# A change to a kernel

A Trainium2 kernel in raw Bass. Each change is traced through the code before it is run; then its result is given, and at the end why.

## The inputs

From the reference program:

~~~python
D_MODEL = 1024
BATCH = 1
SEQ = 256
DEPTH = 2
GRID_W = 64
CTX_LEN = 256
N_MIXERS = 2
EXPAND = 2
D_INNER = EXPAND * D_MODEL
HG_HEAD_DIM = 128
HG_HEADS = D_INNER // HG_HEAD_DIM
HG_CHUNK = 32
N_HG_LAYERS = (DEPTH + 1) // 2
MLA_NOPE_DIM = 128
MLA_ROPE_DIM = 64
MLA_V_DIM = 128
MLA_HEADS = D_INNER // MLA_V_DIM
MLA_Q_RANK = D_MODEL // 4
MLA_KV_RANK = D_MODEL // 8
MLA_SCALE = (MLA_NOPE_DIM + MLA_ROPE_DIM) ** -0.5
N_MLA_LAYERS = DEPTH // 2
ROPE_THETA = 10000.0
ROPE_AXIS_DIM = MLA_ROPE_DIM // 2
Q_BLOCK = 128
NORM_EPS = 1e-6
N_Q_HEADS = 8
N_KV_HEADS = 2
HEAD_DIM = 64
Q_PER_KV = N_Q_HEADS // N_KV_HEADS
ATTN_WIDTH = N_Q_HEADS * HEAD_DIM
KV_WIDTH = N_KV_HEADS * HEAD_DIM
WINDOW = 128
BLOCK = 128
ROPE_BASE = 10000.0
POOL_GROUPS = 4
POOL_GROUP_DIM = 64
POOL_WIDTH = POOL_GROUPS * POOL_GROUP_DIM
POOL_WINDOWS = (2, 4, 8, 16)
FOURIER_GROUPS = 4
FOURIER_GROUP_DIM = 64
FOURIER_WIDTH = FOURIER_GROUPS * FOURIER_GROUP_DIM
N_BRANCHES = 3
D_FF = 2816
def setup_inputs(seed=0):
    out = dict(first_inputs(seed))
    for name, value in second_inputs(seed + 1).items():
        if name != "x":
            out[name + "_2"] = value
    return out
def setup_inputs(seed=0):
    import zlib
    import numpy as np
    out = dict(_drawn_inputs(seed))
    spreads = {}
    factors = {'mla_qa_norm': 2.774,
     'ctx_2': 4.292,
     'norm_mix_2': 8.0,
     'norm_ffn_2': 8.0,
     'attn_sink_2': 8.0,
     'pool_scale_2': 8.0}
    for name, (base, spread) in spreads.items():
        noise = np.random.default_rng([zlib.crc32(name.encode()), seed]).standard_normal(out[name].shape)
        drawn = base * np.exp(spread * noise) if base else spread * noise
        out[name] = __import__('jax').numpy.asarray(drawn.astype(out[name].dtype))
    for name, factor in factors.items():
        out[name] = (out[name] * factor).astype(out[name].dtype)
    return out
~~~

## The kernel

This version passes the check below. Parts that the changes do not touch are left out, as marked.

~~~python
import concourse.bass as bass
from concourse import mybir
from contextlib import ExitStack, contextmanager
import numpy as np
D = 1024
KT = D // 128
CTX = 256
LAT = 256
T = CTX + LAT
NG = T // 128
EPS = 1e-6
HG_HEADS = 16
PAIRS = HG_HEADS // 2
# ... lines 14 to 17 left out
QB_W = 192
# ... lines 19 to 24 left out
def wait_apart(eng, sem, value):
    if not isinstance(value, int):
        reg = eng.to_reg(value)
        eng.wait_ge(sem, 1)
        eng.wait_ge(sem, reg)
        return
    eng.wait_ge(sem, value)
def raised(n):
    return n + 1
class Steps:
    def __init__(self, eng, sem):
        self.eng, self.sem, self.n = eng, sem, 0
    def mark(self, ins):
        self.n = self.n + 1
        ins.then_inc(self.sem, 1)
    def settle(self):
        self.eng.wait_ge(self.sem, self.n)
# ... lines 42 to 56 left out
class Ring:
    WORDS = 12288
    def __init__(self, mem, loaded, used):
        self.mem, self.loaded, self.used = mem, loaded, used
        self.stages, self.count, self.loads = {}, 0, [0] * len(loaded)
        self.last = []
    def stage(self, name, slots, words, turns, parts):
        need = []
        for j in range(slots):
            lo, hi = j * words, (j + 1) * words
            need.append(max([n + 1 for a, b, s, n in self.last if (a < hi and lo < b) or s == j], default=0))
        self.stages[name] = dict(slots=slots, words=words, turns=turns, parts=parts, first=self.count,
                                 loads=list(self.loads), need=need)
        for j in range(slots):
            self.last.append((j * words, (j + 1) * words, j, self.count + slots * (turns - 1) + j))
            self.loads[j] += 16 * parts[j] * turns
        self.count += slots * turns
        if slots * words > self.WORDS:
            raise ValueError("the slots do not fit")
    def slot(self, name, j):
        w = self.stages[name]["words"]
        return self.mem[:, j * w:(j + 1) * w]
    def wait_loaded(self, eng, name, j, turn):
        s = self.stages[name]
# ... lines 81 to 97 stand in the diff
    V, S, PE = nc.vector, nc.scalar, nc.tensor
    ctx = ExitStack()
    with ctx:
        def sb(name, words, dt=F32):
            return ctx.enter_context(nc.sbuf_tensor(name, [128, words], dt))[:, :]
        def sem(name):
            return ctx.enter_context(nc.semaphore(name))
        ps = ctx.enter_context(nc.psum_tensor("ps", [128, 8, 512], F32))[:, :, :]
        STAT = 7
        def view(ap, *dims, at=0):
            return bass.AP(ap.tensor, ap.offset + at, [list(ap.ap[0])] + [list(d) for d in dims])
        xT = sb("xT", KT * T).rearrange("p (k t) -> p k t", k=KT)
        hT = sb("hT", KT * T).rearrange("p (k t) -> p k t", k=KT)
        ring_mem = sb("ring_mem", Ring.WORDS)
        ident = sb("ident", 128)
        ones = {n: sb(f"ones{n}", 128) for n in (1024, 256, 128)}
        VEC = 520
        vecs = sb("vecs", VEC)
        COND, PRE, POST, MIX, FFN, FINAL, OG, QAG, KVG, PSC, ADAB, MODB, CONV = (
            0, 32, 48, 64, 80, 96, 104, 105, 107, 108, 112, 160, 256)
        sil = sb("sil", 32)
        mod_a = [sb(f"mod_a{i}", 48).rearrange("p (m c) -> p m c", c=2) for i in range(2)]
        mod_b = [sb(f"mod_b{i}", 96).rearrange("p (m c) -> p m c", c=2) for i in range(2)]
        coef = sb("coef", 16).rearrange("p (m c) -> p m c", c=2)
# ... lines 122 to 134 left out
        at = Place()
        x_in = at(4 * D).rearrange("p (g d) -> p g d", g=4)
        v_in = [at(128) for _ in range(6)]
        at = Place()
# ... lines 139 to 155 left out
        at = Place()
# ... lines 157 to 171 left out
        at = Place()
# ... lines 173 to 197 left out
        ctx2_in = view(pooled, (D, 2), (1, D))
        at = Place()
        hid = at(FT * T).rearrange("p (f t) -> p f t", f=FT)
# ... lines 201 to 207 stand in the diff
        vec_turned, vec_ready, x_turned, x_copied = sem("vec_turned"), sem("vec_ready"), sem("x_turned"), sem("x_copied")
        sig_c, sil_ready = sem("sig_c"), sem("sil_ready")
        mod_summed, mod_ready = sem("mod_summed"), sem("mod_ready")
        squared, stat_summed, root_ready, normed, h_ready = (
            sem("squared"), sem("stat_summed"), sem("root_ready"), sem("normed"), sem("h_ready"))
        proj_full, act_freed, dve_freed, sig_ready = sem("proj_full"), sem("act_freed"), sem("dve_freed"), sem("sig_ready")
        unpacked, moved, lv_full, lv_free, merged = (
            sem("unpacked"), sem("moved"), sem("lv_full"), sem("lv_free"), sem("merged"))
        kt_full, kt_free, st_full, st_ready, o_full, o_squared, ms_full, rt_ready, o_ready = (
            sem("kt_full"), sem("kt_free"), sem("st_full"), sem("st_ready"), sem("o_full"), sem("o_squared"),
            sem("ms_full"), sem("rt_ready"), sem("o_ready"))
        y_kept, x_added = sem("y_kept"), sem("x_added")
        mp_full, mp_act_kept, mp_dve_kept, rot_full, z_signed, z_kept = (
            sem("mp_full"), sem("mp_act_kept"), sem("mp_dve_kept"), sem("rot_full"), sem("z_signed"), sem("z_kept"))
        s_full, s_max, s_exp, p_ready, pt_full, pt_kept, pv_full, pv_kept = (
            sem("s_full"), sem("s_max"), sem("s_exp"), sem("p_ready"), sem("pt_full"), sem("pt_kept"), sem("pv_full"),
            sem("pv_kept"))
        in_full, in_act_kept, in_dve_kept, qj_ready, k_turned = (
            sem("in_full"), sem("in_act_kept"), sem("in_dve_kept"), sem("qj_ready"), sem("k_turned"))
        br_full, br_act_kept, br_dve_kept = sem("br_full"), sem("br_act_kept"), sem("br_dve_kept")
        mg_full, gates_ready, mg_read, y_ready, out_full = (
            sem("mg_full"), sem("gates_ready"), sem("mg_read"), sem("y_ready"), sem("out_full"))
# ... lines 230 to 250 stand in the diff
        sq_base = {name: sum(k for _, k in NORMS[:n]) for n, (name, _) in enumerate(NORMS)}
        HNORMS = [("hg_pre", 2), ("mla_pre", 2), ("mix0", 2), ("ffn0", 2), ("mix1", 2), ("ffn1", 1)]
        h_no = {name: n for n, (name, _) in enumerate(HNORMS)}
        h_base = {name: 8 * sum(p for _, p in HNORMS[:n]) for n, (name, _) in enumerate(HNORMS)}
        h_end = {name: h_base[name] + 8 * p for name, p in HNORMS}
        def norm_scalar(act, name, src, sq, n):
            k_n = dict(NORMS)[name]
            for k in range(k_n):
                S.activation(sq(k), src(k), ACT.Square).then_inc(squared, 1)
# ... lines 260 to 262 left out
            S.activation(root[:, 0:n], ps[:, STAT, 0:n], ACT.Sqrt, bias=eps).then_inc(root_ready, 1)
# ... lines 264 to 276 left out
        def normed_vector(name, src, c0, c1):
            for k in range(8):
                V.tensor_tensor(hT[:, k, c0:c1], src(k), rstd[:, 0:c1 - c0], ALU.mult).then_inc(normed, 1)
        def modulate_scalar(act, name, shift, halves):
            for k in range(8):
                act.wait_ge(normed, sq_base[name] + k + 1)
                for c in halves:
                    cols = slice(c * 256, c * 256 + 256)
                    S.activation(hT[:, k, cols], hT[:, k, cols], ACT.Identity, scale=coef[:, k, c:c + 1],
                                 bias=shift[:, k, c:c + 1]).then_inc(h_ready, 1)
# ... lines 287 to 303 left out
        wk = {n: w[n].rearrange("l (k p) n -> l p k n", p=128) for n in
              ("ada_w", "hg_w_in", "hg_w_out", "mla_w_in", "mla_w_qb", "mla_w_kvb", "mla_w_out", "w_mod_2", "w_in_2",
               "w_br_pool_2", "w_br_four_2", "w_out_2", "w_up_2", "w_down_2")}
        def strip(name, j, k):
            return ring.slot(name, j).rearrange("p (k n) -> p k n", k=k)
        HG_ORDER = (2, 3, 0, 4, 1)
        @block.sync
# ... lines 311 to 321 stand in the diff
                       (strip("mla_a", 1, 8)[:, :, 192:256], mw[:, :, 384:448])])
            ring.fill(sp, "mla_z", lambda j, t: [(strip("mla_z", j, 8), mw[:, :, bass.ds(t * 1024 + j * 256 + 448, 256)])])
            def mla_b(j, t):
                nope = ring.slot("mla_b", j)[:, 0:512].rearrange("p (k h c) -> p k h c", k=2, h=2)
                rope = ring.slot("mla_b", j)[:, 512:768].rearrange("p (k h c) -> p k h c", k=2, h=2)
                pair = t * 2 + j
                out_ = []
                for k in range(2):
                    src = wk["mla_w_qb"][0][:, k, bass.ds(pair * (2 * QB_W), 2 * QB_W)].rearrange("p (h c) -> p h c", h=2)
                    out_ += [(nope[:, k], src[:, :, 0:128]), (rope[:, k], src[:, :, 128:192])]
                return out_ + [(ring.slot("mla_b", j)[:, 768:1280], wk["mla_w_kvb"][0][:, 0, bass.ds(pair * (2 * KVB_W), 2 * KVB_W)])]
# ... lines 333 to 339 stand in the diff
                        return [(s, wk["w_in_2"][l][:, :, j * 256:j * 256 + 256])]
                    s = s.rearrange("p k (n h c) -> p k n h c", n=2, h=2)
                    return [(s[:, :, n, h, :], wk["w_in_2"][l][:, :, 256 + h * 256 + j * 128 - 128 + n * 64:][:, :, 0:64])
                            for n in range(2) for h in range(2)]
                ring.fill(sp, f"in{l}", w_in)
                def merge(j, t):
                    if j < 3:
                        return [(strip(f"merge{l}", j, 8), wk["w_in_2"][l][:, :, bass.ds(t * 256 + (1280 + j * 1024), 256)])]
                    s = strip(f"merge{l}", 3, 8)
                    cols = bass.ds(t * 256, 256)
                    a = w["w_br_attn_2"][l].rearrange("(h j p) n -> h p j n", h=2, p=64)
                    return [(s[0:64, 0:4, :], a[0][:, :, cols]), (s[64:128, 0:4, :], a[1][:, :, cols]),
                            (s[:, 4:6, :], wk["w_br_pool_2"][l][:, :, cols]), (s[:, 6:8, :], wk["w_br_four_2"][l][:, :, cols])]
                ring.fill(sp, f"merge{l}", merge)
                ring.fill(sp, f"out{l}", lambda j, t: [(strip(f"out{l}", j, 8), wk["w_out_2"][l][:, :, j * 256:j * 256 + 256])])
                ring.fill(sp, f"up{l}", lambda j, t: [
                    (strip(f"up{l}", j, 8)[:, :, 0:128], wk["w_up_2"][l][:, :, bass.ds((t * 2 + j) * 128, 128)]),
                    (strip(f"up{l}", j, 8)[:, :, 128:256], wk["w_up_2"][l][:, :, bass.ds((t * 2 + j) * 128 + D_FF, 128)])])
                ring.fill(sp, f"down{l}", lambda j, t: [(strip(f"down{l}", j, FT), wk["w_down_2"][l][:, :, bass.ds(t * 512 + j * 128, 128)])])
            for g in range(4):
# ... lines 360 to 382 stand in the diff
                ring.wait_loaded(pe, "hg_in", j, i)
            n = i * 10 + idx
            first_turn = isinstance(i, int) and i == 0
            if idx in (0, 1):
                if not first_turn:
                    pe.wait_ge(act_freed, i * 6 - 1 + idx)
            elif idx in (2, 3):
                pe.wait_ge(act_freed, i * 6 + idx - 1)
            elif idx in (4, 5):
                pe.wait_ge(act_freed, i * 6 + idx - 1)
            else:
                pe.wait_ge(dve_freed, i * 4 + idx - 5)
            bank = ps[:, idx % 2, :]
# ... lines 396 to 401 stand in the diff
                    return
                mm.then_inc(proj_full, 1)
            else:
                for g in range(2):
                    tok = (2 * m + g) * 128
                    for k in range(8):
                        mm = PE.matmul(bank[:, g * 256:g * 256 + 256], hT[:, k, tok:tok + 128], wj[:, k, :],
# ... lines 409 to 413 left out
        def wait_projected(eng, i, idx):
            if idx % 2:
                eng.wait_ge(strips_used, ring.stages["hg_in"]["first"] + i * 5 + (idx + 1) // 2)
            else:
                eng.wait_ge(proj_full, i * 5 + idx // 2 + 1)
        LV = (3, 4)
        KTB = (2, 5)
        STB = (3, 4, 2)
        OB = (6, 7)
        MSB = (5, 3)
        CHAIN = ((1, 0, 3), (0, 1, 2))
        def hg_scores_tensor(pe, i, term):
# ... lines 426 to 431 left out
            for b in range(2):
                if term:
                    pe.wait_ge(lv_free, i * 16 + 2 * term + b - 1)
                for u in range(4 * b, 4 * b + 4):
                    dst = ps[:, LV[b], (u % 4) * 128:(u % 4) * 128 + 128]
# ... lines 437 to 456 left out
        def hg_states_tensor(pe, i):
# ... lines 458 to 460 left out
            for s in range(3):
# ... lines 462 to 464 left out
                        mm = PE.matmul(ps[:, STB[s], (hd * 2 + d) * 128:(hd * 2 + d) * 128 + 128],
                                       kTw[:, 1 - d, hd * 4 + g, :], v_w[:, g, hd * 128:hd * 128 + 128], start=True, stop=True)
# ... lines 467 to 472 stand in the diff
                    dst = ps[:, OB[hd], g * 128:g * 128 + 128]
                    parts = [(v_w[:, g, hd * 128:hd * 128 + 128], A_w[:, u, :])]
# ... lines 475 to 498 left out
        def outer_tensor(pe, name, src, n, kts, freed, freed_base):
            def turn(t, reused):
                for j in range(4):
# ... lines 502 to 504 left out
                    wj = strip(name, j, kts)
# ... lines 506 to 509 left out
            with pe.Fori(1, ring.stages[name]["turns"]) as t:
                turn(t, True)
        def wait_strip(eng, name, j, t):
            s = ring.stages[name]
            eng.wait_ge(strips_used, t * s["slots"] + (s["first"] + j + 1))
        def mla_in_tensor(pe):
            ring.wait_loaded(pe, "mla_a", 0, 0)
# ... lines 517 to 522 stand in the diff
            ring.wait_loaded(pe, "mla_a", 1, 0)
            wj = strip("mla_a", 1, 8)
            for m in range(2):
                for k in range(8):
                    mm = PE.matmul(ps[:, 1 + m, :], wj[:, k, m * 128:m * 128 + 128], hT[:, k, :], start=k == 0, stop=k == 7)
            strip_used(mm)
            with pe.Fori(0, 2) as t:
                for j in range(4):
                    ring.wait_loaded(pe, "mla_z", j, t)
                    pe.wait_ge(z_kept, raised(t * 4 + j))
                    wj = strip("mla_z", j, 8)
# ... lines 534 to 592 left out
        def base(l):
            return dict(combo=32 + 32 * l, pv=8 + 16 * l, rot=9 + 5 * l, qj=1 + 5 * l, pvk=8 + 4 * l,
                        full=5 * l, act=5 * l, dve=3 + 5 * l, br=12 * l, brd=6 * l, bract=4 * l)
        def in_tensor(pe, l):
            b = base(l)
            c0 = CTX * l
            n, groups = T - c0, range(2 * l, NG)
            name = f"in{l}"
# ... lines 601 to 606 stand in the diff
                for k in range(8):
                    mm = PE.matmul(ps[:, 1, g * 128:g * 128 + 128], hT[:, k, g * 128:g * 128 + 128], wj[:, k, 128:256],
                                   start=k == 0, stop=k == 7)
            strip_used(mm)
            ring.wait_loaded(pe, name, 1, 0)
            for j in range(4):
                if j == 2:
                    ring.wait_loaded(pe, name, 2, 0)
                wj = strip(name, 1 + j // 2, 8)
# ... lines 616 to 622 left out
            for s, first_bank in ((3, 6), (4, 0)):
# ... lines 624 to 627 left out
                wj = strip(name, s, 8)
# ... lines 629 to 712 left out
        def merge_tensor(pe, l):
# ... lines 714 to 717 left out
            with pe.Fori(0, 4) as t:
                for m in range(2):
                    for j in range(3):
# ... lines 721 to 724 left out
                        wj = strip(name, j, 8)
# ... lines 726 to 731 left out
                    wj = strip(name, 3, 8)
# ... lines 733 to 744 left out
        def out_tensor(pe, l):
            n, c0 = T - CTX * l, CTX * l
            pe.wait_ge(y_ready, raised(8 * l + 8))
            for j in range(4):
                ring.wait_loaded(pe, f"out{l}", j, 0)
                wj = strip(f"out{l}", j, 8)
# ... lines 751 to 757 left out
        def up_tensor(pe, l):
            n, c0 = T - CTX * l, CTX * l
            name = f"up{l}"
            def turn(t, reused):
                for j in range(2):
                    ring.wait_loaded(pe, name, j, t)
                    if reused:
                        pe.wait_ge(conv_ready, t * 2 + (j - 1 + FT * l))
# ... lines 766 to 771 stand in the diff
            turn(0, False)
            with pe.Fori(1, FT // 2) as t:
                turn(t, True)
        XB = dict(hg_out=0, mla_out=8, out0=16, down0=24, out1=32, down1=40)
        @block.tensor
        def _(pe):
# ... lines 778 to 780 left out
            for n, rows in enumerate(VROWS):
                bank, col = (6, at_) if n < 5 else (7, 0)
                mm = PE.transpose(ps[:, bank, col:col + rows], v_in[n][0:rows, :], ident[0:rows, 0:rows])
# ... lines 784 to 786 left out
            for k in range(KT):
                if k >= 4:
                    pe.wait_ge(x_copied, k - 3)
                for g in range(NG):
# ... lines 791 to 813 stand in the diff
            pe.wait_ge(ctx2_loaded, 16)
            for k in range(KT):
# ... lines 816 to 819 left out
                    mm.then_inc(x_turned, 1)
            outer_tensor(pe, "mla_out", lambda k: ozm[:, k, :], LAT, 16, y_kept, 8)
            pe.wait_ge(x_copied, KT + 4)
# ... lines 823 to 838 stand in the diff
            norm_tensor(pe, "final", lambda k: hT[:, k, 0:LAT], ones[1024], LAT)
            pe.wait_ge(h_ready, FINAL_READY)
# ... lines 841 to 846 left out
        def hg_project_scalar(act, i, idx):
# ... lines 848 to 850 left out
            first_turn = isinstance(i, int) and i == 0
# ... lines 852 to 871 left out
        def hg_mean_scalar(act, i):
# ... lines 873 to 875 left out
            for hd in range(2):
                act.wait_ge(ms_full, i * 2 + hd + 1)
                S.activation(hg_root[hd], ps[:, MSB[hd], :], ACT.Sqrt, bias=eps).then_inc(rt_ready, 1)
        hg_root = (root, rstd)
        def y_scalar(act, name, n, base_):
            with act.Fori(0, 2) as t:
                for j in range(4):
                    wait_strip(act, name, j, t)
                    S.activation(view(hT, (1, n), at=t * (4 * T) + j * T), ps[:, j, 0:n], ACT.Copy).then_inc(y_kept, 1)
# ... lines 885 to 921 left out
        def attend_scalar(act, l):
# ... lines 923 to 926 left out
            with act.Fori(0, 4) as j:
                def exp(c):
# ... lines 929 to 933 left out
                    S.activation(stb[:, c % 4, 3:4], sink[:, bass.ds(j + (l * 8 + h2 * 4), 1)], ACT.Exp,
                                 bias=stb[:, c % 4, 1:2]).then_inc(s_exp, 1)
# ... lines 936 to 952 left out
                S.activation(view(brT, (1, T - CTX * l), at=j * T + CTX * l), ps[:, 7, CTX * l:T], ACT.Copy).then_inc(pv_kept, 1)
        def branches_scalar(act, l):
            b = base(l)
            ns = 2 - l
            for gp in range(2):
                act.wait_ge(br_full, b["br"] + 2 + 2 * ns + gp + 1)
                S.activation(brT[:, 4 + gp, l * 256:T], ps[:, gp, l * 256:T], ACT.Identity,
                             scale=vecs[:, PSC + 2 * l + gp:PSC + 2 * l + gp + 1]).then_inc(br_act_kept, 1)
# ... lines 961 to 989 left out
        def _(act):
            for rows, src in VSRC:
                tile_, r0, r1 = rows
                act.dma_start(v_in[tile_][r0:r1, :], src).then_inc(vec_loaded, 16)
            act.dma_start(sink, bass.AP(w["attn_sink_2"].tensor, 0, [[0, 128], [1, 16]])).then_inc(vec_loaded, 16)
            act.wait_ge(vec_ready, 1)
            S.activation(sil, vecs[:, 0:32], ACT.Sigmoid).then_inc(sig_c, 1)
# ... lines 997 to 1014 left out
            act.wait_ge(x_added, 8)
# ... lines 1016 to 1021 left out
            for l in range(2):
                n, c0 = T - CTX * l, CTX * l
                act.wait_ge(x_added, 16 + 16 * l)
# ... lines 1025 to 1031 left out
                act.wait_ge(x_added, 24 + 16 * l)
# ... lines 1033 to 1035 left out
            act.wait_ge(x_added, 48)
            norm_scalar(act, "final", lambda k: xT[:, k, CTX:T], lambda k: hT[:, k, 0:LAT], LAT)
            for k in range(8):
                act.wait_ge(normed, sq_base["final"] + k + 1)
                S.activation(hT[:, k, 0:LAT], hT[:, k, 0:LAT], ACT.Identity, scale=vecs[:, FINAL + k:FINAL + k + 1]).then_inc(h_ready, 1)
# ... lines 1041 to 1049 left out
        def hg_scores_vector(dve, st, i, term):
            for b in range(2):
                wait_apart(dve, lv_full, i * 16 + 2 * term + b + 1)
                dst = A_w[:, 4 * b:4 * b + 4, :]
                src = ps[:, LV[b], :].rearrange("p (u t) -> p u t", u=4)
                if term == 0:
                    V.tensor_copy(dst, src).then_inc(lv_free, 1)
                else:
                    mask = view(masks_i, (0, 4), (1, 128), at=(term - 1) * 128)
                    V.copy_predicated(dst, mask, src).then_inc(lv_free, 1)
# ... lines 1060 to 1066 left out
            V.tensor_tensor(comb(Kw, h), comb(Kw, h), view(Tw, (2 * h, n), (-PC - h, 2), (0, h), at=PC + h), ALU.mult).then_inc(merged, 1)
# ... lines 1068 to 1070 left out
        def hg_states_vector(dve, st, i):
            for s in range(3):
                dve.wait_ge(st_full, i * 3 + s + 1)
                for hd in range(2):
                    for d in range(2):
                        src = ps[:, STB[s], (hd * 2 + d) * 128:(hd * 2 + d) * 128 + 128]
                        dst = St[:, d, hd, s, :]
                        if s == 0:
                            ins = V.tensor_copy(dst, src)
                        else:
                            tot = Tw[:, d * PC + (hd * 4 + CHAIN[d][s]) * 128:][:, 0:1]
                            ins = V.scalar_tensor_tensor(dst, St[:, d, hd, s - 1, :], tot, src, ALU.mult, ALU.add)
                if s < 2:
                    st.link(ins)
                else:
                    ins.then_inc(st_ready, 1)
        def hg_gate_vector(dve, i, idx):
            m = idx % 2
            first_turn = isinstance(i, int) and i == 0
# ... lines 1090 to 1095 left out
            else:
                V.tensor_tensor(view(oz, (1, T), at=(i * 2 + m) * T), bank, sg[:, m, :], ALU.mult).then_inc(dve_freed, 1)
        def hg_read_vector(dve, st, i):
            for hd in range(2):
# ... lines 1100 to 1103 left out
                V.scalar_tensor_tensor(zs, o_tmp[:, hd, :], vecs[:, OG:OG + 1], hg_root[hd], ALU.mult, ALU.mult).then_inc(o_ready, 1)
        def post_vector(dve, st, name, gate, gain, c0, n):
# ... lines 1106 to 1109 left out
            for k in range(8):
                dve.wait_ge(normed, sq_base[name] + k + 1)
                for s in range(n // 256):
                    c = s + c0 // 256
                    cols = slice(c0 + s * 256, c0 + s * 256 + 256)
# ... lines 1115 to 1125 stand in the diff
            return V.tensor_tensor(dst, dst, tmp, ALU.add)
        def mla_vector(dve, st):
            wait_strip(dve, "mla_a", 0, 0)
# ... lines 1129 to 1132 left out
            with dve.Fori(0, 2) as t:
# ... lines 1134 to 1142 left out
            V.scalar_tensor_tensor(kva, kva, vecs[:, KVG:KVG + 1], rstd, ALU.mult, ALU.mult).then_inc(normed, 1)
# ... lines 1144 to 1182 left out
        def attend_vector(dve, st, l):
# ... lines 1184 to 1188 left out
            with st.loop(0, 4, 1 + 4 * nc_) as j:
# ... lines 1190 to 1195 left out
                V.tensor_tensor(qj[:, CTX:T], qj[:, CTX:T], q_rot, ALU.add).then_inc(qj_ready, 1)
# ... lines 1197 to 1236 left out
        def merge_vector(dve, st, l):
            n, c0 = T - CTX * l, CTX * l
            with st.loop(0, 4, 2) as t:
                for m in range(2):
                    M = t * 2 + m
                    dve.wait_ge(y_ready, raised(M + 8 * l))
                    for j in range(3):
                        dve.wait_ge(gates_ready, raised(M * 3 + (24 * l + j + 1)))
                        wait_merge(dve, l, t, m, 3 + j)
                        ins = V.tensor_tensor(brg[:, j, 0:n], ps[:, 3 + j, 0:n], gts[:, j, 0:n], ALU.mult)
                    ins.then_inc(mg_read, 1)
                    dve.wait_ge(mg_read, raised(M + (8 * l + 1)))
                    st.link(V.tensor_tensor(brg[:, 0, 0:n], brg[:, 0, 0:n], brg[:, 1, 0:n], ALU.add))
                    V.tensor_tensor(view(yT, (1, n), at=M * T + c0), brg[:, 0, 0:n], brg[:, 2, 0:n], ALU.add).then_inc(y_ready, 1)
        def add_gated(k, bank, gate, l):
            for c in range(l, 2):
                cols = view(xT, (1, 256), at=k * T + c * 256)
                ins = V.scalar_tensor_tensor(cols, ps[:, bank, (c - l) * 256:(c - l) * 256 + 256],
                                             gate(k, c), cols, ALU.mult, ALU.add)
            ins.then_inc(x_added, 1)
# ... lines 1257 to 1265 left out
        def up_vector(dve, st, l):
# ... lines 1267 to 1269 left out
            with st.loop(0, FT // 2, 4) as t:
                for j in range(2):
                    f = t * 2 + j
                    dve.wait_ge(tap_ready, f * 2 + (2 * FT * l + 2))
                    for k, (d0, s0) in ((0, (1, 0)), (2, (0, 1))):
                        for part in range(2):
                            a = 2 * j + part
                            dst = view(acc, (256, ns), (1, 255), at=a * T + d0)
                            src = ps[:, a, 0:n].rearrange("p (s t) -> p s t", s=ns)[:, :, s0:s0 + 255]
                            ins = V.scalar_tensor_tensor(dst, src, tap(k, f, part), dst, ALU.mult, ALU.add)
                        if k == 0:
                            st.link(ins)
                        else:
                            ins.then_inc(conv_ready, 1)
                for j in range(2):
# ... lines 1285 to 1287 left out
                    V.tensor_tensor(view(hid, (1, n), at=f * T), acc[:, 2 * j, 0:n], sgf[:, j, 0:n], ALU.mult).then_inc(hid_ready, 1)
# ... lines 1289 to 1294 left out
        def _(dve):
# ... lines 1296 to 1305 left out
            V.tensor_copy(vecs[:, 0:432], ps[:, 6, 0:432])
            V.tensor_copy(vecs[:, 432:520], ps[:, 7, 0:88]).then_inc(vec_ready, 1)
            dve.wait_ge(sig_c, 1)
            V.tensor_tensor(sil, sil, vecs[:, 0:32], ALU.mult).then_inc(sil_ready, 1)
# ... lines 1310 to 1316 stand in the diff
            norm_vector(dve, st, "hg_pre", T)
# ... lines 1318 to 1323 stand in the diff
                for term in range(1, 8):
                    hg_scores_vector(dve, st, i, term)
# ... lines 1326 to 1338 stand in the diff
            mla_vector(dve, st)
            for n in range(4):
                dve.wait_ge(x_turned, KT + n + 1)
                V.tensor_copy(xT[:, 2 * n:2 * n + 2, 0:CTX], ps[:, 4 + n, :].rearrange("p (k t) -> p k t", k=2)).then_inc(x_copied, 1)
# ... lines 1343 to 1350 stand in the diff
                in_vector(dve, st, l)
                attend_vector(dve, st, l)
                branches_vector(dve, l)
                merge_vector(dve, st, l)
                out_vector(dve, l)
                dve.wait_ge(h_ready, h_end[f"mix{l}"])
                modulate_coef(st, mod_b[l][:, 32:40, :], vecs[:, FFN + 8 * l:FFN + 8 * l + 8])
                norm_vector(dve, st, f"ffn{l}", n)
# ... lines 1359 to 1375 left out
        def _(pool):
# ... lines 1377 to 1381 left out
            pool.wait_ge(o_ready, raised(2 * PAIRS))
            pool.dma_start(ctx2_in, w["ctx_2"][0].rearrange("(g p) d -> p g d", p=128)).then_inc(ctx2_loaded, 16)
            nc.gpsimd.memset(poolw, 0.0).then_inc(pool_step, 1)
            for dst, name in ((cosb, "cosb"), (sinb, "sinb"), (rotb, "rotb"), (cosm, "cosm"), (sinm, "sinm"), (rotm, "rotm"),
                              (amask, "amask"), (poolm, "poolm"), (dftm, "dftm"), (dftc, "dftc")):
                pool.dma_start(dst, const[name]).then_inc(tab_loaded, 16)
# ... lines 1388 to 1392 left out
def tables():
# ... lines 1394 to 1401 left out
    row, col = np.floor(pos / 64).astype(f), (pos % 64).astype(f)
# ... lines 1403 to 1462 left out
~~~

## The check

Each version is built for the chip and then run in the instruction-level simulator with its race detector on. The run must end, and the outputs must be finite and agree with the reference within bounds. A version can fail by a data race, a semaphore race, a deadlock, NaN or inf, wrong values, a read of memory that it has not written, or a refusal by the build. The simulator fills memory that was never written with NaN and refuses most reads of bytes that still belong to an earlier tile.

## Change 1, to the kernel above

~~~diff
--- before.py
+++ after.py
@@ -81,17 +81,18 @@
         eng.wait_ge(self.loaded[j], s["loads"][j] + 16 * s["parts"][j] * (turn + 1))
     def fill(self, sp, name, copies):
         s = self.stages[name]
-        def turn_of(t, first):
-            for j in range(s["slots"]):
-                need = s["need"][j] if first else s["first"] + s["slots"] * (t - 1) + j + 1
-                if not first or need:
-                    wait_apart(sp, self.used, need)
-                for dst, src in copies(j, t):
-                    sp.dma_start(dst, src).then_inc(self.loaded[j], 16)
-        turn_of(0, True)
+        self.fill_turn(sp, name, copies, 0, range(s["slots"]), True)
         if s["turns"] > 1:
             with sp.Fori(1, s["turns"]) as t:
-                turn_of(t, False)
+                self.fill_turn(sp, name, copies, t, range(s["slots"]), False)
+    def fill_turn(self, sp, name, copies, t, slots, first):
+        s = self.stages[name]
+        for j in slots:
+            need = s["need"][j] if first else s["first"] + s["slots"] * (t - 1) + j + 1
+            if not first or need:
+                wait_apart(sp, self.used, need)
+            for dst, src in copies(j, t):
+                sp.dma_start(dst, src).then_inc(self.loaded[j], 16)
 def build(nc, w, const, out):
     F32, I32 = mybir.dt.float32, mybir.dt.int32
     ALU, ACT, AX = mybir.AluOpType, mybir.ActivationFunctionType, mybir.AxisListType.X
@@ -201,7 +202,8 @@
         acc = at(4 * T).rearrange("p (b t) -> p b t", b=4)
         sgf = at(2 * T).rearrange("p (b t) -> p b t", b=2)
         o_out = arena[:, 0:2 * D].rearrange("p (g d) -> p g d", g=2)
-        loaded = [sem(f"slot{j}_loaded") for j in range(6)]
+        loaded = [sem(f"slot{j}_loaded") for j in range(5)]
+        side_loaded, side_used = [sem(f"side{s}_loaded") for s in range(2)], sem("side_used")
         strips_used = sem("strips_used")
         x_loaded, ctx2_loaded, vec_loaded, tab_loaded, msk_loaded = sem("x_loaded"), sem("ctx2_loaded"), sem("vec_loaded"), sem("tab_loaded"), sem("msk_loaded")
         dve_step, act_step, pool_step = sem("dve_step"), sem("act_step"), sem("pool_step")
@@ -230,21 +232,23 @@
         tap_ready, conv_ready, sf_ready, hid_ready = sem("tap_ready"), sem("conv_ready"), sem("sf_ready"), sem("hid_ready")
         o_turned, out_kept, out_stored = sem("o_turned"), sem("out_kept"), sem("out_stored")
         ring = Ring(ring_mem, loaded, strips_used)
-        ring.stage("ada0", 6, 2048, 2, [1] * 6)
+        ring.stage("ada0", 4, 2048, 2, [1] * 4)
         ring.stage("hg_in", 5, 2048, PAIRS, [1] * 5)
         ring.stage("hg_out", 4, 2048, 2, [1] * 4)
-        ring.stage("ada1", 6, 2048, 2, [1] * 6)
         ring.stage("mla_a", 2, 2048, 1, [1, 2])
         ring.stage("mla_z", 4, 2048, 2, [1] * 4)
         ring.stage("mla_b", 2, 1280, PAIRS // 2, [5, 5])
         ring.stage("mla_out", 4, 2048, 2, [1] * 4)
         for l in range(2):
-            ring.stage(f"mod{l}", 6, 2048, 4, [1] * 6)
             ring.stage(f"in{l}", 5, 2048, 1, [1, 4, 4, 1, 1])
             ring.stage(f"merge{l}", 4, 2048, 4, [1, 1, 1, 4])
             ring.stage(f"out{l}", 4, 2048, 1, [1] * 4)
             ring.stage(f"up{l}", 2, 2048, FT // 2, [2] * 2)
             ring.stage(f"down{l}", 4, FT * 128, 2, [1] * 4)
+        SIDES = 16
+        SIDE_AT, SIDE_W = 10240, 1024
+        side_slot = [ring_mem[:, SIDE_AT + s * SIDE_W:SIDE_AT + (s + 1) * SIDE_W].rearrange("p (k n) -> p k n", k=8)
+                     for s in range(2)]
         NORMS = [("hg_pre", 8), ("hg_post", 8), ("mla_pre", 8), ("qa", 2), ("kva", 1), ("mla_post", 8),
                  ("mix0", 8), ("ffn0", 8), ("mix1", 8), ("ffn1", 8), ("final", 8)]
         norm_no = {name: n for n, (name, _) in enumerate(NORMS)}
@@ -311,11 +315,33 @@
         def _(sp):
             sp.dma_start(x_in[:, 0:2, :], w["ctx"][0].rearrange("(g p) d -> p g d", p=128)).then_inc(x_loaded, 16)
             sp.dma_start(x_in[:, 2:4, :], w["x"][0].rearrange("(g p) d -> p g d", p=128)).then_inc(x_loaded, 16)
-            ring.fill(sp, "ada0", lambda j, t: [(strip("ada0", j, 8), wk["ada_w"][0][:, :, bass.ds(t * 1536 + j * 256, 256)])])
-            ring.fill(sp, "hg_in", lambda j, t: [(strip("hg_in", j, 8),
-                      wk["hg_w_in"][0][:, :, bass.ds(t * 256 + HG_ORDER[j] * 2048, 256)])])
+            ring.fill(sp, "ada0", lambda j, t: [(strip("ada0", j, 8), wk["ada_w"][0][:, :, bass.ds(t * 1024 + j * 256, 256)])])
+            def hg_strip(j, t):
+                return [(strip("hg_in", j, 8), wk["hg_w_in"][0][:, :, bass.ds(t * 256 + HG_ORDER[j] * 2048, 256)])]
+            def load_side(t, n, first=False):
+                if n == 0:
+                    src = wk["ada_w"][0][:, :, bass.ds(t * 128 + 2048, 128)]
+                elif n < 4:
+                    src = wk["ada_w"][1][:, :, bass.ds(t * 384 + (n - 1) * 128, 128)]
+                else:
+                    l, m = divmod(n - 4, 6)
+                    src = wk["w_mod_2"][l][:, :, bass.ds(t * 768 + m * 128, 128)]
+                if not first:
+                    wait_apart(sp, side_used, t * SIDES + (n - 1))
+                sp.dma_start(side_slot[n % 2], src).then_inc(side_loaded[n % 2], 16)
+            ring.fill_turn(sp, "hg_in", hg_strip, 0, range(5), True)
+            load_side(0, 0, True)
+            load_side(0, 1, True)
+            with sp.Fori(0, PAIRS - 1) as t:
+                for idx in range(1, 10):
+                    if idx < 9:
+                        for n in (2 * idx, 2 * idx + 1):
+                            load_side(t + n // SIDES, n % SIDES)
+                    if idx % 2:
+                        ring.fill_turn(sp, "hg_in", hg_strip, t + 1, (idx // 2,), False)
+            for n in range(2, SIDES):
+                load_side(PAIRS - 1, n)
             ring.fill(sp, "hg_out", lambda j, t: [(strip("hg_out", j, 16), wk["hg_w_out"][0][:, :, bass.ds(t * 512 + j * 128, 128)])])
-            ring.fill(sp, "ada1", lambda j, t: [(strip("ada1", j, 8), wk["ada_w"][1][:, :, bass.ds(t * 1536 + j * 256, 256)])])
             mw = wk["mla_w_in"][0]
             ring.fill(sp, "mla_a", lambda j, t: [(strip("mla_a", 0, 8), mw[:, :, 0:256])] if j == 0 else
                       [(strip("mla_a", 1, 8)[:, :, 0:192], mw[:, :, 256:448]),
@@ -333,7 +359,6 @@
             ring.fill(sp, "mla_b", mla_b)
             ring.fill(sp, "mla_out", lambda j, t: [(strip("mla_out", j, 16), wk["mla_w_out"][0][:, :, bass.ds(t * 512 + j * 128, 128)])])
             for l in range(2):
-                ring.fill(sp, f"mod{l}", lambda j, t: [(strip(f"mod{l}", j, 8), wk["w_mod_2"][l][:, :, bass.ds(t * 1536 + j * 256, 256)])])
                 def w_in(j, t):
                     s = strip(f"in{l}", j, 8)
                     if j not in (1, 2):
@@ -360,23 +385,32 @@
                 sp.wait_ge(out_kept, g + 1)
             sp.dma_start(out[0].rearrange("(g p) d -> p g d", p=128), o_out).then_inc(out_stored, 16)
             sp.wait_ge(out_stored, 16)
+        def wait_h(pe, name, k):
+            pe.wait_ge(h_ready, h_base[name] + dict(HNORMS)[name] * (k + 1))
         def strip_used(mm):
             mm.then_inc(strips_used, 1)
         def comb(buf, h, u=None):
             n = (PC if u is None else 128) // (2 * h)
             return view(buf, (2 * h, n), (PC + h, 2), (1, h), at=0 if u is None else u * 128)
-        def mods_tensor(pe, name, turns, cond, dst_no):
-            if dst_no:
-                pe.wait_ge(mod_ready, dst_no)
-            with pe.Fori(0, turns) as t:
-                for j in range(6):
-                    ring.wait_loaded(pe, name, j, t)
-                    wj = strip(name, j, 8)
+        def mods_tensor(pe):
+            with pe.Fori(0, 2) as t:
+                for j in range(4):
+                    ring.wait_loaded(pe, "ada0", j, t)
+                    wj = strip("ada0", j, 8)
                     for m in range(2):
                         for k in range(8):
-                            mm = PE.matmul(ps[:, 6, bass.ds(t * 24 + (j * 4 + m * 2), 2)], wj[:, k, m * 128:m * 128 + 128],
-                                           view(sil, (8, 2), at=cond + k), start=k == 0, stop=k == 7)
+                            mm = PE.matmul(ps[:, 6, bass.ds(t * 16 + (j * 4 + m * 2), 2)], wj[:, k, m * 128:m * 128 + 128],
+                                           view(sil, (8, 2), at=k), start=k == 0, stop=k == 7)
                     strip_used(mm)
+        def sides_tensor(pe, i, idx):
+            if not 1 <= idx <= 8:
+                return
+            for n in (2 * idx - 2, 2 * idx - 1):
+                pe.wait_ge(side_loaded[n % 2], i * (8 * SIDES) + 16 * (n // 2 + 1))
+                for k in range(8):
+                    mm = PE.matmul(ps[:, 6, 2 * n:2 * n + 2], side_slot[n % 2][:, k, :], view(sil, (8, 2), at=(0 if n < 4 else 16) + k),
+                                   start=k == 0, stop=k == 7)
+                mm.then_inc(side_used, 1)
         def hg_project_tensor(pe, i, idx):
             j, m = divmod(idx, 2)
             if m == 0:
@@ -396,6 +430,8 @@
             wj = strip("hg_in", j, 8)
             if j < 4:
                 for k in range(8):
+                    if first_turn and idx == 0:
+                        wait_h(pe, "hg_pre", k)
                     mm = PE.matmul(bank, wj[:, k, m * 128:m * 128 + 128], hT[:, k, :], start=k == 0, stop=k == 7)
                 if m == 1:
                     strip_used(mm)
@@ -467,6 +503,8 @@
                 mm.then_inc(st_full, 1)
         def hg_out_tensor(pe, i):
             pe.wait_ge(st_ready, i + 1)
+            if not (isinstance(i, int) and i == PAIRS - 1):
+                pe.wait_ge(mod_ready, i + 3)
             for hd in range(2):
                 for g in range(4):
                     u = hd * 4 + g
@@ -517,6 +555,8 @@
             wj = strip("mla_a", 0, 8)
             for m in range(2):
                 for k in range(8):
+                    if m == 0:
+                        wait_h(pe, "mla_pre", k)
                     mm = PE.matmul(ps[:, 0, m * 256:m * 256 + 256], wj[:, k, m * 128:m * 128 + 128], hT[:, k, CTX:T],
                                    start=k == 0, stop=k == 7)
             strip_used(mm)
@@ -601,6 +641,7 @@
             ring.wait_loaded(pe, name, 0, 0)
             wj = strip(name, 0, 8)
             for k in range(8):
+                wait_h(pe, f"mix{l}", k)
                 mm = PE.matmul(ps[:, 0, :], wj[:, k, 0:128], hT[:, k, :], start=k == 0, stop=k == 7)
             mm.then_inc(in_full, 1)
             for g in range(NG):
@@ -766,6 +807,8 @@
                     wj = strip(name, j, 8)
                     for m in range(2):
                         for k in range(8):
+                            if not reused and j == 0 and m == 0:
+                                wait_h(pe, f"ffn{l}", k)
                             mm = PE.matmul(ps[:, 2 * j + m, 0:n], wj[:, k, m * 128:m * 128 + 128], hT[:, k, c0:T],
                                            start=k == 0, stop=k == 7)
                     strip_used(mm)
@@ -791,23 +834,23 @@
                     mm = PE.transpose(ps[:, k % 4, g * 128:g * 128 + 128], x_in[:, g, k * 128:k * 128 + 128], ident)
                 mm.then_inc(x_turned, 1)
             pe.wait_ge(sil_ready, 1)
-            mods_tensor(pe, "ada0", 2, 0, 0)
+            mods_tensor(pe)
             norm_tensor(pe, "hg_pre", lambda k: hT[:, k, :], ones[1024], T)
-            pe.wait_ge(h_ready, h_end["hg_pre"])
+            pe.wait_ge(mod_ready, 1)
             for idx in range(10):
                 hg_project_tensor(pe, 0, idx)
+                sides_tensor(pe, 0, idx)
             with pe.Fori(1, PAIRS) as i:
                 for idx in range(10):
                     hg_project_tensor(pe, i, idx)
+                    sides_tensor(pe, i, idx)
                     hg_core_after(pe, i - 1, idx)
             for idx in range(10):
                 hg_core_after(pe, PAIRS - 1, idx)
             pe.wait_ge(o_ready, raised(2 * PAIRS))
             outer_tensor(pe, "hg_out", lambda k: oz[:, k, :], T, 16, y_kept, 0)
             norm_tensor(pe, "hg_post", lambda k: oz[:, k, :], ones[1024], T)
-            mods_tensor(pe, "ada1", 2, 0, 1)
             norm_tensor(pe, "mla_pre", lambda k: hT[:, k, :], ones[1024], T)
-            pe.wait_ge(h_ready, h_end["mla_pre"])
             mla_in_tensor(pe)
             mla_pairs_tensor(pe)
             pe.wait_ge(pv_kept, raised(8))
@@ -823,16 +866,13 @@
             norm_tensor(pe, "mla_post", lambda k: ozm[:, k, :], ones[1024], LAT)
             for l in range(2):
                 n, c0 = T - CTX * l, CTX * l
-                mods_tensor(pe, f"mod{l}", 4, 16, 2 + l)
                 norm_tensor(pe, f"mix{l}", lambda k: hT[:, k, :], ones[1024], T)
-                pe.wait_ge(h_ready, h_end[f"mix{l}"])
                 in_tensor(pe, l)
                 attend_tensor(pe, l)
                 branches_tensor(pe, l)
                 merge_tensor(pe, l)
                 out_tensor(pe, l)
                 norm_tensor(pe, f"ffn{l}", lambda k: hT[:, k, 0:n], ones[1024], n)
-                pe.wait_ge(h_ready, h_end[f"ffn{l}"])
                 up_tensor(pe, l)
                 pe.wait_ge(hid_ready, raised(FT * (l + 1)))
                 outer_tensor(pe, f"down{l}", lambda k: hid[:, k, 0:n], n, FT, x_added, XB[f"down{l}"])
@@ -1115,11 +1155,20 @@
                     ins = V.scalar_tensor_tensor(xT[:, k, cols], hT[:, k, s * 256:s * 256 + 256], coef[:, k, c:c + 1],
                                                  xT[:, k, cols], ALU.mult, ALU.add)
                 ins.then_inc(x_added, 1)
-        def mod_vector(dve, name, turns, dst, bias):
-            wait_strip(dve, name, 5, turns - 1)
-            m = turns * 12
-            V.tensor_tensor(dst, ps[:, 6, 0:2 * m].rearrange("p (m c) -> p m c", c=2), view(vecs, (1, m), (0, 2), at=bias),
+        def mod_vector(dve):
+            wait_strip(dve, "ada0", 3, 1)
+            V.tensor_tensor(mod_a[0][:, 0:16, :], ps[:, 6, 0:32].rearrange("p (m c) -> p m c", c=2), view(vecs, (1, 16), (0, 2), at=ADAB),
                             ALU.add).then_inc(mod_ready, 1)
+        def sides_vector(dve, i):
+            dve.wait_ge(side_used, i * SIDES + SIDES)
+            col = 0
+            for dst, first, n, bias in ((mod_a[0], 16, 1, ADAB + 16), (mod_a[1], 0, 3, ADAB + 24), (mod_b[0], 0, 6, MODB),
+                                        (mod_b[1], 0, 6, MODB + 48)):
+                ins = V.tensor_tensor(view(dst, (2, n), (1, 2), at=(i * n + first) * 2),
+                                      ps[:, 6, col:col + 2 * n].rearrange("p (m c) -> p m c", c=2),
+                                      view(vecs, (1, n), (0, 2), at=i * n + bias), ALU.add)
+                col += 2 * n
+            ins.then_inc(mod_ready, 1)
         def rope_vector(st, dst, raw, rot, cos, sin, tmp):
             V.tensor_tensor(tmp, rot, sin, ALU.mult)
             st.link(V.tensor_tensor(dst, raw, cos, ALU.mult))
@@ -1310,7 +1359,7 @@
             for k in range(KT):
                 dve.wait_ge(x_turned, k + 1)
                 V.tensor_copy(xT[:, k, :], ps[:, k % 4, :]).then_inc(x_copied, 1)
-            mod_vector(dve, "ada0", 2, mod_a[0], ADAB)
+            mod_vector(dve)
             dve.wait_ge(mod_ready, 1)
             modulate_coef(st, mod_a[0][:, 8:16, :], vecs[:, PRE:PRE + 8])
             xcol = lambda k: xT[:, k, :]
@@ -1318,6 +1367,7 @@
             normed_vector("hg_pre", xcol, 0, T)
             for idx in range(4, 8):
                 hg_gate_vector(dve, 0, idx)
+            sides_vector(dve, 0)
             def core(i, gates):
                 hg_unpack_vector(dve, st, i)
                 hg_scores_vector(dve, st, i, 0)
@@ -1326,13 +1376,15 @@
                     if gates and term >= 4:
                         hg_gate_vector(dve, i + 1, term)
                 hg_states_vector(dve, st, i)
+                if gates:
+                    sides_vector(dve, i + 1)
                 hg_read_vector(dve, st, i)
             with st.loop(1, PAIRS, LEVELS + 4) as i:
                 core(i - 1, True)
             core(PAIRS - 1, False)
+            dve.wait_ge(mod_ready, PAIRS + 1)
             post_vector(dve, st, "hg_post", mod_a[0][:, 16:24, :], vecs[:, POST:POST + 8], 0, T)
-            mod_vector(dve, "ada1", 2, mod_a[1], ADAB + 24)
-            dve.wait_ge(mod_ready, 2)
+            dve.wait_ge(x_added, 8)
             modulate_coef(st, mod_a[1][:, 8:16, :], vecs[:, PRE + 8:PRE + 16])
             norm_vector(dve, st, "mla_pre", T)
             normed_vector("mla_pre", xcol, 0, T)
@@ -1343,8 +1395,7 @@
             post_vector(dve, st, "mla_post", mod_a[1][:, 16:24, :], vecs[:, POST + 8:POST + 16], CTX, LAT)
             for l in range(2):
                 n, c0 = T - CTX * l, CTX * l
-                mod_vector(dve, f"mod{l}", 4, mod_b[l], MODB + 48 * l)
-                dve.wait_ge(mod_ready, 3 + l)
+                dve.wait_ge(x_added, 16 + 16 * l)
                 modulate_coef(st, mod_b[l][:, 8:16, :], vecs[:, MIX + 8 * l:MIX + 8 * l + 8])
                 norm_vector(dve, st, f"mix{l}", T)
                 normed_vector(f"mix{l}", xcol, 0, T)
~~~

### Trace

1. The hunks in order.
 - `Ring.fill` delegates to the new `fill_turn` with the same wait and the same increment.
 - `loaded` shrinks to 5 semaphores; `side_loaded[0..1]` and `side_used` are added.
 - `ada0` becomes 4 slots × 2 turns. `ada1` and `mod0/1` are dropped. Two side slots take ring words 10240–12287.
 - The sync queue interleaves side loads with `hg_in`.
 - PE gains `wait_h` and `sides_tensor` (bank 6, columns 0–31). `mods_tensor` is ada0 only.
 - `hg_out_tensor` waits on `mod_ready`.
 - `wait_h` enters four consumers, and the whole-norm `h_ready` waits go.
 - DVE gains `sides_vector`; `mod_vector` is narrowed; some waits become `x_added` waits.

2. Column coverage. ada0: `t * 1024 + j * 256` gives 0–2047, chunks 0–15. Side n=0: `t * 128 + 2048` gives chunks 16–23 over eight pairs. Sides 1–3: `t * 384 + (n - 1) * 128` give 24 chunks of layer 1. Sides 4–15: `t * 768 + m * 128` give 48 chunks for each l. The destinations match: `at=(i * n + first) * 2` ends at chunk 24, 24, 48 and 48. Biases end at ADAB+24=136, ADAB+48=160, MODB+48 and MODB+96=256, the bounds of the constants. The conditioning offset is 0 for n<4 and 16 otherwise, as the two old callers had. All 16 columns pairs are used once per pair.

3. Side slot reuse. Side n of pair t is number 16t+n; its slot was last read by number 16t+n-2, so a count of 16t+n-1 is needed. The code waits `t * SIDES + (n - 1)`. First trip: n=2, t=0 waits 1. At idx=8, n=16 becomes (t+1, 0) and waits 16(t+1)-1, so number 14 of pair t is finished. The last pair: n=0,1 come from t=6, n=2–15 from the tail loop, with plain integers. Exact throughout.

4. PE's load count. Each slot receives 8 loads × 16 = 128 per pair; the wait is `i * (8 * SIDES) + 16 * (n // 2 + 1)`. For pair 0, n=15 this is 128; pair 1, n=0 gives 144; pair 7, n=15 gives 1024. Could two loads in flight fill one count? No: a slot's next load is issued only after `side_used` for its previous one, and PE had waited for that load in full.

5. Deadlock between sync and PE? Sync at idx=1 waits for sides 0 and 1, which PE consumes at idx 1, then for `hg_in` slot 0, released by project idx 1 just before. At idx=7 it waits for counts 16t+13 and 16t+14, then slot 3 (project idx 7). At idx=9 it waits for slot 4 (project idx 9). PE's idx 8 needs sides 14 and 15, issued once sides 12 and 13 are used at PE idx 7. Sync never waits on something PE issues only after a load still ahead on sync.

6. Ring bookkeeping. `first` is 0 for ada0 and 8 for hg_in; PE uses 8 strips in ada0, then five per pair. `wait_strip(dve, "ada0", 3, 1)` is 1·4+0+3+1 = 8. `hg_in` slot 4 has `need` 0, and nothing earlier wrote it. With `t + 1` passed, `first + 5 * t + j + 1` is turn t's use. The printed users compute from `first`.

7. Memory overlap of the side area. Five 2048-word slots end at 10240. `down` has 4 × 2816 = 11264 words, so its slot 3 covers 8448–11263 and runs into side slot 0, unknown to `self.last`. Can down0 write early? It waits for later strips_used counts from out/up/merge users, which PE issues after every side matmul; matmuls complete in program order, as the Trainium skill's TensorE page states. PE had also waited for the side loads. That overlap is ordered.

8. Bank 6 before pair 0. The ada0 columns 0–31 are read by `mod_vector`, which increments `mod_ready` to 1. PE now has `pe.wait_ge(mod_ready, 1)` before the projections, so the first side write follows the read.

9. Bank 6 against `OB = (6, 7)`. In turn i PE writes sides at idx 1–8; `hg_out_tensor(i-1)` then overwrites bank 6. It waits `mod_ready >= (i-1)+3 = i+2`, which is 1 + (i+1) increments, thus `sides_vector(i)`. First: pair 0's output waits 3, reached by `sides_vector(1)`. Last waiting: pair 6 waits 9. Pair 7 has no later sides and skips the wait. For this not to hang, the output must come after sides idx 8 in the turn. The body of `hg_core_after` is left out; eight terms, then states, then output in ten places leaves idx 9, but that is not printed.

10. The reverse direction: sides of turn i+1 at idx 1 overwrite O of pair i-1. Who read O? The squaring path feeds `o_squared`, and the drain loop `for idx in range(10)` shows that each pair's core work, means included, is all issued by idx 9. DVE may read O in `hg_read_vector` (lines left out). `sides_tensor` has no wait for that itself. It starts at idx 1, after `hg_core_after(pe, i, 0)`, whose operands come from DVE's `hg_unpack_vector(i)`, behind `hg_read_vector(i-1)` in DVE's FIFO. That wait is in lines left out. Term 0 takes no printed `lv_free` wait, so a DVE-side wait there is already what protects the LV banks. This remains the most exposed access.

11. Sides 0 to sides 1: DVE reads pair 0 in `sides_vector(dve, 0)` before the loop, hence before unpack(0); the same idx 0 wait orders turn 1. PE does not write bank 6 between the last `side_used` and that point, so no PE/DVE collision shows.

12. DVE's position: `sides_vector(i)` waits 16i+16 after `hg_states_vector(i-1)` and before the read. PE reaches side idx 8 without needing anything later on DVE; `hg_out` needs `st_ready` and `mod_ready`, both ahead of the read. No cycle. The four adds take one PSUM and one SBUF input, which is legal, and only the last increments, valid on a strict FIFO.

13. `start=True` in one bank: each side's eight-k group closes before the next opens, so clearing bits harms no open sum; earlier columns keep their data.

14. Removed `h_ready` waits. `wait_h` at k waits base + halves·(k+1); at k=7 this equals `h_end`. In `hg_project`, `mla_in`, `in_tensor` and `up_tensor` it guards the first k loop, and later reads come after it. The first matmul also follows DVE's normed k=0, so earlier PSUM readers on DVE are behind it.

15. Removed `mod_ready` 2 to 4 waits. `dve.wait_ge(mod_ready, PAIRS + 1)` = 9 covers all three later tables. The new `x_added` waits 8, 16 and 32 match the totals XB gives (mla_out from 8, out0 from 16, down0 from 24), and order xT and `coef` before reuse.

16. Weighing: counts, columns and slots agree, and no certain fault appears. The riskiest access is the idx-1 side write into bank 6 after O of the previous pair, closed by `hg_core_after(pe, i - 1, idx)` at idx 0 and, for the other direction, by `pe.wait_ge(mod_ready, i + 3)`. A data race there would be the likeliest failure if the unseen wait were weaker. The forecast is a pass.

Verdict before the run: it passes the check (chance of passing: 80 in 100).

### Result

The version passed the check.

## Why change 1 passed

A near version failed with a data race:

~~~text
RaceCondition: Single-core race (core 0)
WRITE(coef) without proper synchronization with prior op READ(coef) which is DVE instruction #582, but this WRITE is only synchronized with DVE instructions through #581.
Prior Instruction I-5878 : DVE TensorScalarPtr wait:S[normed]>=9 out=[dt.float32@xT_set:[[4096, 128], [1, 256]]] in=[dt.float32@hT_set:[[4096, 128], [1, 256]], dt.float32@coef_set:[[16, 128], [1, 1]], dt.float32@xT_set:[[4096, 128], [1, 256]]] op0=AluOpType.mult reverse0=False op1=AluOpType.add reverse1=False apply_transpose=False is_tensor_scalar_addr=False is_scalar_tensor_tensor=True is_tensor_tensor_scan=False negate_second_output=False 
[cut]
~~~

From that version to this one:

~~~diff
--- before.py
+++ after.py
@@ -1385,4 +1385,5 @@
             dve.wait_ge(mod_ready, PAIRS + 1)
             post_vector(dve, st, "hg_post", mod_a[0][:, 16:24, :], vecs[:, POST:POST + 8], 0, T)
+            dve.wait_ge(x_added, 8)
             modulate_coef(st, mod_a[1][:, 8:16, :], vecs[:, PRE + 8:PRE + 16])
             norm_vector(dve, st, "mla_pre", T)
@@ -1395,4 +1396,5 @@
             for l in range(2):
                 n, c0 = T - CTX * l, CTX * l
+                dve.wait_ge(x_added, 16 + 16 * l)
                 modulate_coef(st, mod_b[l][:, 8:16, :], vecs[:, MIX + 8 * l:MIX + 8 * l + 8])
                 norm_vector(dve, st, f"mix{l}", T)
~~~

The weakest place is `coef`, rewritten while `post_vector` may still be reading it. `post_vector` reads `coef[:, k, c:c + 1]` in 16 DVE operations for `hg_post` (8 values of k, two halves), and the next `modulate_coef` writes `coef`.

Before the change, `mod_vector(dve, "ada1", ...)` stood between them. `dve.wait_ge(mod_ready, 2)` waited on an add queued behind those reads, and VectorE's queue is strict FIFO per the Trainium skill's TensorE page. The change moves that work into `sides_vector`, and its wait, `dve.wait_ge(mod_ready, PAIRS + 1)`, precedes `post_vector`, so it cannot cover these reads.

`dve.wait_ge(x_added, 8)` restores the order: the eighth increment is on the last of the 16 operations. `16 + 16 * l` gives 16 after `mla_post`, covering that second set of reads.

The near version lacks both lines. Its message names a `coef` read waiting `S[normed]>=9`; `sq_base["hg_post"]` is 8, so this is k = 0 of `hg_post`. The write is likely the `modulate_coef` before `mla_pre`. The deciding rule is the message's: a DVE write needs synchronization with an earlier DVE read. The skill's VectorE page warns of same-engine read-after-write, not of this write after a read. Dropping only one of the lines is not run.

The trace in hindsight. Step 15 decided it: waits 8, 16 and 32 "order xT and `coef` before reuse". The counts recompute: eight `x_added` increments per use, with `XB` reaching 16 at `out0` and 32 at `out1`. It did not say that the removed `mod_ready` waits had also ordered the `coef` reads, which is the near version's fault; step 16 ranked bank 6 first instead.

Steps 9 and 10 rest on left-out lines (`hg_core_after`, `hg_unpack_vector`, the reads in `hg_read_vector`); the passing run settles those bank 6 doubts for the checker, not for the chip.

To carry over. When a change moves an instruction and its self-wait earlier on an engine, list every buffer reuse which that wait also ordered, and check that a later wait that covers the last reader (on its own increment or on that of an instruction queued behind it), or an explicit drain, replaces it.
